# A change to a kernel

A Trainium2 kernel in Tile. Each change is traced through the code before it is run; then its result is given, and at the end why.

## The inputs

From the reference program:

~~~python
D_MODEL = 1024
BATCH = 1
SEQ = 256
DEPTH = 1
EPS = 1e-6
CONV_WIDTH = 4
N_BRANCHES = 3
GMLP_WIDTH = D_MODEL
GMLP_GROUPS = 8
GMLP_GROUP_DIM = GMLP_WIDTH // GMLP_GROUPS
GMLP_CHUNK = 128
LRU_WIDTH = D_MODEL
LRU_HEADS = 8
LRU_HEAD_DIM = LRU_WIDTH // LRU_HEADS
LRU_C = 8.0
SSD_WIDTH = D_MODEL
SSD_HEAD_DIM = 64
SSD_HEADS = SSD_WIDTH // SSD_HEAD_DIM
SSD_GROUPS = 4
SSD_HEADS_PER_GROUP = SSD_HEADS // SSD_GROUPS
SSD_STATE = 128
SSD_CHUNK = 128
SSD_CONV_DIM = SSD_WIDTH + 2 * SSD_GROUPS * SSD_STATE
MLP_HIDDEN = 4 * D_MODEL
GMLP_IN = 2 * GMLP_WIDTH
LRU_IN = 2 * LRU_WIDTH
SSD_IN = SSD_WIDTH + SSD_CONV_DIM + SSD_HEADS
GATE_IN = N_BRANCHES * D_MODEL
D_IN = GMLP_IN + LRU_IN + SSD_IN + GATE_IN
SPLIT_POINTS = (GMLP_IN,
                GMLP_IN + LRU_IN,
                GMLP_IN + LRU_IN + SSD_WIDTH,
                GMLP_IN + LRU_IN + SSD_WIDTH + SSD_CONV_DIM,
                GMLP_IN + LRU_IN + SSD_IN)
HEAD_DIM = 64
ATT_HEADS = 8
D_FF = 2816
def setup_inputs(seed=0):
    out = dict(first_inputs(seed))
    for name, value in second_inputs(seed + 1).items():
        if name != "x":
            out[name + "_2"] = value
    return out
def setup_inputs(seed=0):
    import zlib
    import numpy as np
    out = dict(_drawn_inputs(seed))
    spreads = {}
    factors = {'lru_b_r': 8.0,
     'lru_b_i': 6.653,
     'rwkv_w2_2': 2.798,
     'rwkv_k_k_2': 2.768,
     'rwkv_lnx_w_2': 3.679,
     'rwkv_lnx_b_2': 22.2,
     'ffn2_post_g_2': 3.543,
     'attn_out_g_2': 2.824,
     'rwkv_r_k_2': 2.892}
    for name, (base, spread) in spreads.items():
        noise = np.random.default_rng([zlib.crc32(name.encode()), seed]).standard_normal(out[name].shape)
        drawn = base * np.exp(spread * noise) if base else spread * noise
        out[name] = __import__('jax').numpy.asarray(drawn.astype(out[name].dtype))
    for name, factor in factors.items():
        out[name] = (out[name] * factor).astype(out[name].dtype)
    return out
~~~

## The kernel

This version passes the check below. Parts that the changes do not touch are left out, as marked.

~~~python
import itertools
import numpy as np
from contextlib import ExitStack
import concourse.bass as bass
import concourse.tile as tile
from concourse import mybir
from concourse.masks import make_identity
from concourse._compat import with_exitstack
F = mybir.dt.float32
R = mybir.dt.float32r
I32 = mybir.dt.int32
AF = mybir.ActivationFunctionType
OP = mybir.AluOpType
P = 128
S = 256
D = 1024
HEAD = (("t", "tp"), ("tmp", "tm"))
BETWEEN = "dddd" + "A" + "wwwww" + "0000" + "wwwww" + "B" + "wwwwwwwwww" + "tttttttt" + "11" + "tt" + "11"
class Core:
    def __init__(self, ctx, tc, slots=26, wraw=2, wsp=5):
        self.tc = tc
        self.nc = nc = tc.nc
        pool = lambda name, bufs: ctx.enter_context(tc.tile_pool(name=name, bufs=bufs))
# ... lines 24 to 26 left out
        self.bp = pool("bp", slots)
        self.sp = pool("sp", 1)
        self.dp = ctx.enter_context(tc.tile_pool(name="dp", bufs=1, space=bass.MemoryType.DRAM))
        self.ps = ctx.enter_context(tc.tile_pool(name="ps", bufs=4, space=bass.MemoryType.PSUM))
# ... lines 31 to 37 left out
    def const(self, shape, name, dtype=F):
        return self.cp.tile(shape, dtype, name=name)
    def psum(self, name="b", tag="b"):
        self.n += 1
        return self.ps.tile([P, 512], F, tag=tag, name=f"{name}_{self.n}")
    def m4(self, shape, name, dtype=F):
        self.n += 1
        return self.bp.tile(shape, dtype, tag="m4", name=f"{name}_{self.n}")
    def m2(self, shape, name, dtype=F):
        self.n += 1
        return self.sp.tile(shape, dtype, tag="m2", name=f"{name}_{self.n}", bufs=8)
    def m1(self, shape, name, dtype=F):
        self.n += 1
        return self.sp.tile(shape, dtype, tag="m1", name=f"{name}_{self.n}", bufs=7)
    def sm(self, shape, name, dtype=F):
        self.n += 1
        return self.sp.tile(shape, dtype, tag="sm", name=f"{name}_{self.n}", bufs=16)
    def fpair(self, name, dtype=F):
        return [self.m4([P, 4, S], f"{name}{i}", dtype) for i in range(2)]
    def fhl(self, name):
        return self.fpair(name + "h", R), self.fpair(name + "l", R)
    def plan(self, chunks):
        self.chunks += chunks
    def take(self, *spec):
        if self.taken == len(self.chunks):
            self.chunks.append(spec)
            self.record.append(spec)
        want = self.chunks[self.taken]
        assert want[0].tensor.name == spec[0].tensor.name and want[1:5] == spec[1:5], (want, spec)
        self.taken += 1
        while len(self.loaded) < min(self.taken + self.ahead, len(self.chunks)):
            self.load()
        self.finish()
        out, self.loaded[self.taken - 1] = self.loaded[self.taken - 1], None
        return out
    def load(self):
        self.finish()
        out = []
        self.loading = self.wstream(out, *self.chunks[len(self.loaded)])
        self.loaded.append(out)
        next(self.loading)
    def step(self):
        next(self.loading, None)
    def finish(self):
        for _ in self.loading:
            pass
    def wstream(self, out, w, r0, kt, c0, ncol, opts=""):
# ... lines 85 to 87 left out
        raw = self.wrawp.tile([P, kt, ncol], F, tag="raw", name=f"raw_{n}")
        nc.sync.dma_start(raw, w[r0:r0 + kt * P, c0:c0 + ncol].rearrange("(k p) n -> p k n", p=P))
        yield
        for j in range(kt * ncol // 1024):
# ... lines 92 to 98 left out
            else:
                hi, lo = [self.wspp.tile(shp, R, tag=f"w{t}", name=f"w{t}_{n}_{j}") for t in ("hi", "lo")]
# ... lines 101 to 105 left out
    def mm_f(self, out, w, x, m=P):
        nc = self.nc
        wh, wl = w
        xh, xl = x
        for k in range(8):
            a = wh[:, k, :m]
            bh, bl = xh[k // 4][:, k % 4, :], xl[k // 4][:, k % 4, :]
            nc.tensor.matmul(out, a, bh, start=k == 0, stop=False)
            nc.tensor.matmul(out, a, bl, start=False, stop=False)
            nc.tensor.matmul(out, wl[:, k, :m], bh, start=False, stop=k == 7)
    def mm_t(self, out, ah, al, w, k, c0, n, start, stop):
        nc = self.nc
        wh, wl = w
        nc.tensor.matmul(out, ah, wh[:, k, c0:c0 + n], start=start, stop=False)
        nc.tensor.matmul(out, ah, wl[:, k, c0:c0 + n], start=False, stop=False)
        nc.tensor.matmul(out, al, wh[:, k, c0:c0 + n], start=False, stop=stop)
    def split(self, hi, lo, src, eng=None):
        nc = self.nc
        nc.scalar.activation(hi, src, AF.Copy)
        (eng or nc.vector).tensor_tensor(lo, src, hi.bitcast(F), op=OP.subtract)
    def bcast(self, vec, n=D):
        g = self.m4([P, n], "gain")
        self.nc.sync.dma_start(g, bass.AP(tensor=vec.tensor, offset=vec.offset, ap=[[0, P], [1, n]]))
        return g
    def units_f(self, w, c0, x, width=256, opts=""):
        units = self.take(w, 0, 8, c0, width, opts)
        for j in range(width // P):
            ps = self.psum("pf")[:, :S]
            self.mm_f(ps, units[j], x)
            yield j, ps
    def proj_f(self, w, c0, x, then, width=256):
        units = self.take(w, 0, 8, c0, width)
        ps = self.psum("pf")
        for j in range(width // P):
            self.mm_f(ps[:, j * S:(j + 1) * S], units[j], x)
        then(ps)
# ... lines 142 to 144 left out
        def products(tok, i, u, units):
            ts = slice(tok * P, (tok + 1) * P)
            for k in (2 * u, 2 * u + 1):
                self.mm_t(out[tok], xh[i][:, k, ts], xl[i][:, k, ts], units[u], k % 2, 0, 512,
                          i == 0 and k == 0, i == 1 and k == 3)
# ... lines 150 to 162 left out
    def proj_t(self, w, c0, x, then):
        ps = []
        for _ in self.units_t(w, c0, x, ps):
            pass
        for tok in range(2):
            then(ps[tok], tok)
    def junk(self, n):
        self.n += 1
        return self.sp.tile([P, n], mybir.dt.bfloat16, tag="m2", name=f"junk_{self.n}", bufs=8)
    def rstd_of(self, ss, n, eps, cols=1):
        nc = self.nc
        r = self.sm([P, cols], "rstd")
        nc.vector.tensor_scalar(r, ss, 1.0 / n, eps, op0=OP.mult, op1=OP.add)
        nc.gpsimd.tensor_tensor(r, r, self.neghalf[:, :cols], op=OP.pow)
        return r
    def sumsq(self, src, n=D):
        ss = self.sm([P, 1], "ss")
        self.nc.scalar.activation(self.junk(n), src, AF.Square, accum_out=ss)
        return ss
    def turned(self, src, q):
        tp = self.psum("tp")
        for i in range(4):
            self.nc.tensor.transpose(tp[:, i * P:(i + 1) * P], src[:, (q * 4 + i) * P:(q * 4 + i + 1) * P], self.ident)
        return tp
    def turned_split(self, tp, x, tok, q):
        ts = slice(tok * P, (tok + 1) * P)
        self.split(x[0][q][:, :, ts], x[1][q][:, :, ts], tp.rearrange("p (k t) -> p k t", t=P))
    def transposed(self, src, x, tok):
        for q in range(2):
            self.turned_split(self.turned(src, q), x, tok, q)
    def rstd2(self, ss):
        s = self.sm([P, 1], "s1")
        self.nc.vector.tensor_tensor(s, ss[:, 0:1], ss[:, 1:2], op=OP.add)
        return self.rstd_of(s, D, 1e-6)
    def squares(self, src):
        ss = self.sm([P, 2], "ss")
        for c in range(2):
            self.nc.scalar.activation(self.junk(512), src[c], AF.Square, accum_out=ss[:, c:c + 1])
            yield ss
    def scaled_x(self, h, r, gain, x, tok):
        xn = self.m4([P, D], "xn")
        tps = []
        for q in range(2):
            qs = slice(q * 512, (q + 1) * 512)
            self.nc.vector.scalar_tensor_tensor(xn[:, qs], h[:, qs], r, gain[:, qs], op0=OP.mult, op1=OP.mult)
            tps.append(self.turned(xn, q))
            yield
        for q in range(2):
            self.turned_split(tps[q], x, tok, q)
            yield
    def norm_x(self, h, gain, x, tok):
        for ss in self.squares([h[:, :512], h[:, 512:]]):
            yield
        r = self.rstd2(ss)
        yield
        yield from self.scaled_x(h, r, gain, x, tok)
    def norm_f(self, h, gain):
        x = self.fhl("x")
        for tok in range(2):
            for _ in self.norm_x(h[tok], gain, x, tok):
                pass
        return x
# ... lines 225 to 243 left out
    def weights(self, n):
        n += self.taken
        while len(self.loaded) < min(n, len(self.chunks)):
            self.load()
            yield
            for _ in self.loading:
                yield
    def between(self, after, acc, downs, head=None):
        gens = {"0": after.steps(0, acc[0]), "1": after.steps(1, acc[1]), "d": downs, "w": self.weights(4)}
        if head:
            gens["t"], gens["u"] = head(after.x, 0), head(after.x, 1)
        for c in BETWEEN.replace("A", "0" * after.pre_steps).replace("B", "1" * after.pre_steps):
            next(gens.get(c, iter(())), None)
        for c in "d01tu":
            for _ in gens.get(c, ()):
                pass
class Ffn:
# ... lines 261 to 273 left out
    def up_chunk(self, j, i, opts):
        w = self.ups[i % len(self.ups)]
        return w, 0, 8, (j if self.glu else 2 * j + i) * 256, 256, opts
    def plan(self):
        out = []
        for j in range(self.groups):
            out += [self.up_chunk(j, i, HEAD[j][i]) for i in range(2)]
        for kind, s in self.seq:
            if kind == "U":
                out += [(w, 0, 8, s * 256, 256, "") for w in self.ups]
            else:
                out.append((self.wd, s * 256, 2, 0, 1024, "m" if s >= self.n - self.keep else ""))
        return out
    def hidden(self, s):
        t = self.act[s] = self.k.m4([P, 4, S], f"act{s}", R)
        return t
# ... lines 290 to 315 left out
    def turn(self):
# ... lines 317 to 323 left out
        for b in range(width // P):
            nc.tensor.transpose(tp[:, b * P:(b + 1) * P], sg[:, b * P:(b + 1) * P], k.ident)
        for i, s in enumerate(self.heads[j]):
            t = self.hidden(s) if tok == 0 else self.act[s]
            k.split(t[:, :2, ts], t[:, 2:, ts], tp[:, i * 256:(i + 1) * 256].rearrange("p (k t) -> p k t", t=P))
    def up(self, s, x):
        k, nc = self.k, self.k.nc
        ps = []
# ... lines 332 to 346 left out
    def down(self, s, d, tok):
        ts = slice(tok * P, (tok + 1) * P)
        a = self.act[s]
        for c in range(2):
            for k in range(2):
                self.k.mm_t(self.acc[tok][c], a[:, k, ts], a[:, 2 + k, ts], d[k], 0, c * 512, 512,
                            s == 0 and k == 0, s == self.n - 1 and k == 1)
# ... lines 354 to 374 left out
    def tail(self):
        for s, d in self.kept:
            self.down(s, d, 1)
            yield
class Residual:
    def __init__(self, core, h, post, factor=1.0, pre=None, plan=(), also=None):
        self.k, self.h, self.post, self.factor, self.pre, self.plan, self.also = core, h, post, factor, pre, plan, also
        self.pre_steps = 5 if post is None else 8
    def load(self):
        k = self.k
        k.plan(self.plan)
        if self.also:
            self.also()
        self.gpost = None if self.post is None else k.bcast(self.post)
        if self.pre is not None:
            self.gpre, self.x = k.bcast(self.pre), k.fhl("x")
    def steps(self, tok, acc):
        k = self.k
        yield from k.added(self.h[tok], acc, self.gpost, self.factor)
        if self.pre is not None:
            yield from k.norm_x(self.h[tok], self.gpre, self.x, tok)
# ... lines 396 to 402 left out
XO = "h"
PLAN1 = []
class Block1:
    def load_params(self, specs, name, pool):
# ... lines 407 to 409 left out
        out = pool.tile([P, ng * P], F, name=name)
# ... lines 411 to 413 left out
        at = 0
# ... lines 415 to 429 left out
    def softplus(self, x, p, n):
# ... lines 431 to 433 left out
        nc.scalar.activation(e, x, AF.Abs)
        nc.scalar.activation(e, e, AF.Exp, scale=-1.0)
        nc.vector.tensor_scalar(s, e, 2.0, None, op0=OP.add)
        nc.vector.reciprocal(s, s)
# ... lines 438 to 445 left out
    def conv(self, ps, dst, fb, wcol, bcol, nb):
        nc = self.nc
        pr = self.par
        tap = lambda k: pr[:, wcol + k * nb + fb:wcol + k * nb + fb + 1]
        nc.scalar.activation(dst, ps, AF.Identity, scale=tap(3), bias=pr[:, bcol + fb:bcol + fb + 1])
        for k in (2, 1, 0):
            d = 3 - k
            nc.vector.scalar_tensor_tensor(dst[:, d:], ps[:, :S - d], tap(k), dst[:, d:], op0=OP.mult, op1=OP.add)
    def block1(self, h, a, nxt):
        with self.tc.tile_pool(name="b1p", bufs=1) as self.b1:
            return self.block1_in(h, a, nxt)
    def block1_in(self, h, a, nxt):
# ... lines 458 to 462 left out
        for _ in PLAN1[:2]:
# ... lines 464 to 467 left out
        for _ in self.norm_x(h[0], gain, x, 0):
            pass
        second = self.norm_x(h[1], gain, x, 1)
        for _ in range(3):
            next(second)
        v = self.gmlp_v(a, x, second)
        for _ in range(5):
            next(v)
        self.par, self.col = self.load_params(specs, "par1", self.b1)
        self.causal = self.b1.tile([P, P], F, name="causal")
# ... lines 478 to 493 left out
        after = Residual(self, h, None, pre=a["norm_mlp_g"], plan=mlp.plan())
# ... lines 495 to 497 left out
        def products(tok):
            ts = slice(tok * P, (tok + 1) * P)
            for i in range(2):
                for n in range(2):
                    if tok == 0:
                        self.ahead = 1 if i * n == 0 else 0
                        units[i, n] = self.take(a["w_out"], i * 512, 4, n * 512, 512, "m" if i else "")
                    for k in range(4):
                        self.mm_t(acc[tok][n], mg[0][i][:, k, ts], mg[1][i][:, k, ts], units[i, n][k // 2], k % 2, 0, 512,
                                  i == 0 and k == 0, i == 1 and k == 3)
                    yield
        for _ in products(0):
# ... lines 510 to 515 left out
    def ssd(self, a, x):
# ... lines 517 to 528 left out
        dskip = self.b1.tile([P, 16], F, name="dskip")
# ... lines 530 to 546 left out
        csd = self.dp.tile([16, S], F, name="csd")
        nc.sync.dma_start(csd, cs)
        def stream_xbc(dst, chunks):
            for ch in chunks:
                for j, ps in self.units_f(w_in, 5120 + ch * 256, x, opts=XO):
                    d = dst[:, (2 * ch) % 4 + j]
                    self.conv(ps, d, 2 * ch + j, col["scw"], col["scb"], 16)
                    sg = self.m2([P, S], "sg")
                    nc.scalar.activation(sg, d, AF.Sigmoid)
                    nc.gpsimd.tensor_tensor(d, d, sg, op=OP.mult)
                    yield
# ... lines 558 to 561 left out
        tp = self.psum("dtT")
        for i, src in enumerate((dt, cs)):
            for c in range(2):
                nc.tensor.transpose(tp[:, (i * 2 + c) * 16:(i * 2 + c + 1) * 16], src[:, c * P:(c + 1) * P],
                                    self.ident[:16, :16])
        dcT = self.b1.tile([P, 4, 16], F, name="dcT")
        nc.vector.tensor_copy(dcT, tp[:, :64].rearrange("p (a h) -> p a h", h=16))
        dtT, csT = dcT[:, 0:2], dcT[:, 2:4]
        ecs = self.b1.tile([P, 16], F, name="ecs")
# ... lines 571 to 576 left out
        wst = self.b1.tile([P, 16], F, name="wst")
# ... lines 578 to 595 left out
        def by_token(q):
            hs = slice(q * 8, q * 8 + 8)
            hb = lambda t: t[:, hs].unsqueeze(2).to_broadcast([P, 8, 64])
            for c in range(2):
                tp = self.psum("xt")
                for i in range(4):
                    nc.tensor.transpose(tp[:, i * P:(i + 1) * P], xsF[q][:, i, c * P:(c + 1) * P], self.ident)
                nc.scalar.activation(xsT[c][:, hs], v512(tp), AF.Copy)
                nc.gpsimd.tensor_tensor(xdt[c][:, hs], xsT[c][:, hs], hb(dtT[:, c]), op=OP.mult)
            nc.vector.tensor_tensor(xw[:, hs], xsT[0][:, hs], hb(wst), op=OP.mult)
            for c in range(2):
                nc.gpsimd.tensor_tensor(xsT[c][:, hs], xsT[c][:, hs], hb(dskip), op=OP.mult)
        def states(q):
            sp = self.psum("st")
            for j in range(2):
                g = 2 * q + j
                nc.tensor.matmul(sp[:, j * 256:(j + 1) * 256], bT[:, g * P:(g + 1) * P],
                                 xw[:, g * 4:g * 4 + 4].rearrange("p h d -> p (h d)"), start=True, stop=True)
            nc.scalar.activation(st[:, q * 8:q * 8 + 8], v512(sp), AF.Copy)
        yield from stream_xbc(xsF[0], (0, 1))
        for i, _ in enumerate(stream_xbc(xsF[1], (2, 3))):
            yield
            if i == 0:
# ... lines 619 to 672 left out
    def ssd_z(self, a, x, ys):
        nc = self.nc
        z = [self.m4([P, D], f"z{c}") for c in range(2)]
        for n in range(2):
# ... lines 677 to 679 left out
            for tok in range(2):
                zv = z[tok][:, n * 512:(n + 1) * 512]
                nc.scalar.activation(zv, ps[tok], AF.Sigmoid)
                nc.vector.tensor_tensor(zv, ps[tok], zv, op=OP.mult)
            if n == 0:
# ... lines 685 to 702 left out
    def lru(self, a, x, ys):
# ... lines 704 to 708 left out
        c8 = self.b1.tile([P, 8], F, name="c8")
        nc.vector.tensor_scalar(c8, lam, 8.0, None, op0=OP.mult)
        wg = [self.m4([P, 8, P], f"wri{i}") for i in range(2)]
        for i, nm in enumerate(("lru_w_r", "lru_w_i")):
            nc.sync.dma_start(wg[i], a[nm].rearrange("h i j -> i h j"))
        xc = self.fpair("xc")
        for fb in range(0, 8, 2):
            for j, ps in self.units_f(w_in, 2048 + fb * P, x, opts=XO):
                self.conv(ps, xc[fb // 4][:, fb % 4 + j], fb + j, col["lcw"], col["lcb"], 8)
                yield
        rg = self.fpair("rg")
        ig = self.fpair("ig")
        for q in range(2):
            for e in range(2):
                for dst, i, b in ((rg[q], 0, "br"), (ig[q], 1, "bi")):
# ... lines 724 to 727 left out
                    for j in range(2):
                        k = col[b] + 4 * q + 2 * e + j
                        nc.scalar.activation(dst[:, 2 * e + j], ps[:, j * S:(j + 1) * S], AF.Sigmoid, bias=par[:, k:k + 1])
                yield
            nc.gpsimd.tensor_tensor(rg[q], rg[q], c8[:, 4 * q:4 * q + 4].unsqueeze(2).to_broadcast([P, 4, S]), op=OP.mult)
# ... lines 733 to 738 left out
        for q in range(2):
            nc.scalar.activation(rg[q], rg[q], AF.Exp, scale=-1.0)
            nc.scalar.activation(den[q], rg[q], AF.Square)
            nc.vector.scalar_tensor_tensor(den[q], den[q], 1.0, tau[q], op0=OP.add, op1=OP.mult)
# ... lines 743 to 755 left out
    def lru_gate(self, a, x):
        gt = self.gt = self.fpair("gt")
        for fb in range(0, 8, 2):
            for j, ps in self.units_f(a["w_in"], 3072 + fb * P, x):
                self.nc.scalar.activation(gt[fb // 4][:, fb % 4 + j], ps, AF.Gelu_apprx_tanh)
                yield
    def gmlp_v(self, a, x, second):
# ... lines 763 to 776 left out
        lnb = self.bcast(a["gmlp_ln_b"])
        bs = self.bcast(a["gmlp_b_s"])
        for c in range(2):
            bst = self.sm([P, 2, 6], "bst")
# ... lines 781 to 792 left out
        for q in range(2):
# ... lines 794 to 798 left out
            yield
        bsv = bs.rearrange("p (g t) -> p g t", t=P)
        mixed = self.mixed = self.fpair("mixed")
        for q in range(2):
# ... lines 803 to 810 left out
    def gmlp_u(self, a, x, ys):
        nc = self.nc
        ya = ys["a"] = self.fhl("ya")
        for q in range(2):
            u = self.m4([P, 4, S], "u")
            for ch in range(2):
                for j, ps in self.units_f(a["w_in"], (2 * q + ch) * 256, x):
                    b = 2 * ch + j
                    self.last_gelu = nc.scalar.activation(u[:, b], ps, AF.Gelu_apprx_tanh)
                    nc.gpsimd.tensor_tensor(u[:, b], self.mixed[q][:, b], u[:, b], op=OP.mult)
                    self.split(ya[0][q][:, b], ya[1][q][:, b], u[:, b])
                    yield
    def merge(self, a, x, ys, out):
        nc = self.nc
        col, par, w_in = self.col, self.par, a["w_in"]
        merged = self.fpair("merged")
        for n, br in enumerate("acb"):
            b = "abc".index(br)
            gts = self.fpair("gate")
            for ch in range(4):
                for j, ps in self.units_f(w_in, 7184 + b * 1024 + ch * 256, x):
                    fb = 2 * ch + j
                    k = col["bg"] + b * 8 + fb
                    nc.scalar.activation(gts[fb // 4][:, fb % 4], ps, AF.Sigmoid, bias=par[:, k:k + 1])
                    yield
            if n == 2:
                mg = self.fhl("mg")
                out.append(mg)
            for ch in range(4):
                for j, ps in self.units_f(a["w_branch_" + br], ch * 256, ys[br]):
                    fb = 2 * ch + j
                    m, g = merged[fb // 4][:, fb % 4], gts[fb // 4][:, fb % 4]
# ... lines 843 to 850 left out
class BlockEnd:
    def __init__(self, core, h, fin, pre, plan):
        self.k, self.h, self.fin, self.pre, self.plan = core, h, fin, pre, plan
        self.pre_steps = 3
    def load(self):
        k = self.k
        k.plan(self.plan)
        self.gfin, self.gpre, self.x = k.bcast(self.fin), k.bcast(self.pre), k.fhl("x")
    def steps(self, tok, acc):
        k, h = self.k, self.h[tok]
        nc = k.nc
        ss = [k.sm([P, 2], "ss") for _ in range(2)]
        for c, _ in enumerate(k.added(h, acc)):
            hv = h[:, c * 512:(c + 1) * 512]
            nc.scalar.activation(k.junk(512), hv, AF.Square, accum_out=ss[0][:, c:c + 1])
            nc.vector.tensor_tensor(hv, hv, self.gfin[:, c * 512:(c + 1) * 512], op=OP.mult)
            nc.scalar.activation(k.junk(512), hv, AF.Square, accum_out=ss[1][:, c:c + 1])
            yield
        t, r = k.sm([P, 2], "t"), k.sm([P, 2], "r")
        for i in range(2):
            nc.vector.tensor_tensor(t[:, i:i + 1], ss[i][:, 0:1], ss[i][:, 1:2], op=OP.add)
        nc.vector.tensor_scalar(t, t, 1.0 / D, None, op0=OP.mult)
        nc.vector.tensor_scalar(t[:, 0:1], t[:, 0:1], 1e-6, None, op0=OP.add)
        nc.vector.reciprocal(r[:, 0:1], t[:, 0:1])
        nc.vector.tensor_scalar(t[:, 1:2], t[:, 1:2], r[:, 0:1], 1e-6, op0=OP.mult, op1=OP.add)
        nc.gpsimd.tensor_tensor(r, t, k.neghalf[:, :2], op=OP.pow)
        both = k.sm([P, 1], "both")
        nc.vector.tensor_tensor(both, r[:, 0:1], r[:, 1:2], op=OP.mult)
        yield
        yield from k.scaled_x(h, both, self.gpre, self.x, tok)
        nc.gpsimd.tensor_scalar(h, h, r[:, 0:1], None, op0=OP.mult)
NEG = -1e30
CH = 64
NC = S // CH
ORDER = """
rr rrrr rr r rr r
p r p r p r p r
p a p a p a p a
r b b
a rr a rr a a b b
a r a r a r a a r a
a a a a a a a a a a a a a
r aaaaaaaaaaaaaaaa
oooooooo
rrrr
r o r o r o r o r o r o r o r o r r
"""
class Block2:
    def mix_plan(self, w, wo):
        return [(w, i * 512, 4, 1024, 512, "m" if i == 0 else "") for i in range(2)] + [
            (w, 0, 8, c, n, "h") for c, n in ((3072, 256), (2048, 256), (2304, 256), (1536, 256), (1792, 256),
                                              (2560, 256), (2816, 256))] + [
            (w, i * 512, 4, 0, 512, "h") for i in range(2)] + [(w, 0, 8, 3328, 128, "")] + [
            (w, i * 512, 4, 512, 512, "h") for i in range(2)] + [
            (wo, i * 512, 4, n * 512, 512, "mp" if i else "p") for i in range(2) for n in range(2)]
    def mix_setup(self, a):
        nc = self.nc
        self.wm = a["w_in"]
        self.par2 = self.load_params(
            [("mp", a["rwkv_mu_prev"], 15), ("mn", a["rwkv_mu_next"], 15), ("w0", a["rwkv_w0"], 8), ("a0", a["rwkv_a0"], 8),
             ("kk", a["rwkv_k_k"], 4), ("ka", a["rwkv_k_a"], 4), ("rk", a["rwkv_r_k"], 4), ("lw", a["rwkv_lnx_w"], 4),
             ("lb", a["rwkv_lnx_b"], 4)], "par2", self.mp)
        self.masks = self.rwkv_masks()
        self.rope = self.mt([P, 2, 2, 64], "rope")
        nc.sync.dma_start(self.rope, a["rope"].rearrange("c (t p) d -> p c t d", p=P))
        self.identr = self.mt([P, P], "identr", R)
        nc.gpsimd.tensor_copy(self.identr, self.ident)
    def mix_head(self, x, tok):
        ts = slice(tok * P, (tok + 1) * P)
        ps = self.psum("va")
        if tok == 0:
            self.vu = []
        for i in range(2):
            if tok == 0:
                self.vu.append(self.take(self.wm, i * 512, 4, 1024, 512))
            for u in range(2):
                for k in (2 * u, 2 * u + 1):
                    self.mm_t(ps, x[0][i][:, k, ts], x[1][i][:, k, ts], self.vu[i][u], k % 2, 0, 512,
                              i == 0 and k == 0, i == 1 and k == 3)
                yield
        if tok == 0:
            self.va = self.m4([P, 2, 512], "va")
        self.nc.scalar.activation(self.va[:, tok], ps, AF.Copy)
# ... lines 934 to 949 left out
    def products(self, i, n, tok, units, mix, acc):
        ts = slice(tok * P, (tok + 1) * P)
        if i == 0:
            acc[tok][n] = self.psum("mo", "a")
        for k in range(4):
            self.mm_t(acc[tok][n], mix[0][i][:, k, ts], mix[1][i][:, k, ts], units[k // 2], k % 2, 0, 512,
                      i == 0 and k == 0, i == 1 and k == 3)
            yield
    def w_out(self, w, mix, acc, after):
        for n in range(2):
            units = self.take(w, 0, 4, n * 512, 512)
            for tok in range(2):
                yield from self.products(0, n, tok, units, mix, acc)
        after.load()
        self.last_units = []
        for n in range(2):
            self.ahead = 1 - n
            self.last_units.append(self.take(w, 512, 4, n * 512, 512))
            yield from self.products(1, n, 0, self.last_units[n], mix, acc)
    def w_out_last(self, mix, acc):
        for n in range(2):
            for _ in self.products(1, n, 1, self.last_units[n], mix, acc):
                pass
            yield
    def mt(self, shape, name, dtype=F):
        return self.mp.tile(shape, dtype, name=name)
    def attention(self, a, x, mix):
        qkv = yield from self.att_proj(a, x)
        yield from self.att_mix(a, qkv, mix)
    def att_proj(self, a, x):
# ... lines 980 to 983 left out
        for i in range(2):
            T = self.m4([P, 4, S], "qkT"[i:i + 1] + "T")
# ... lines 986 to 999 left out
            def turn(i, q, tok):
                tp = self.psum("qt", "a")
                for b in range(4):
                    nc.tensor.transpose(tp[:, b * P:(b + 1) * P], q[:, b * P:(b + 1) * P], self.ident)
                nc.scalar.activation(qkT[i][:, :, tok * P:(tok + 1) * P], tp.rearrange("p (b t) -> p b t", t=P), AF.Copy,
                                     scale=0.125 if i == 0 else 1.0)
            ps = []
            for u, _ in enumerate(self.units_t(w, i * 512, x, ps)):
                if i == 1 and u == 0:
                    for tok in range(2):
# ... lines 1010 to 1015 left out
        raw = self.m2([P, 2, S], "mraw")
# ... lines 1017 to 1021 left out
    def att_mix(self, a, qkv, mix):
# ... lines 1023 to 1030 left out
        def scores(u):
# ... lines 1032 to 1047 left out
            for j in range(2):
                hd = 2 * (2 * bp + j) + e
                nc.scalar.activation(p[:, j], s3[:, j], AF.Exp, bias=mx[:, j:j + 1], accum_out=den[qt][:, hd:hd + 1])
            work[u] = p
        def turn(u):
            p = work[u]
            tp = self.psum("pT", "a")
            for j in range(2):
                for kt in range(2):
                    nc.tensor.transpose(tp[:, (2 * j + kt) * P:(2 * j + kt + 1) * P], p[:, j, kt * P:(kt + 1) * P], self.ident)
            pT = work[u] = self.m2([P, 2, 2, P], "pT")
            nc.scalar.activation(pT, tp.rearrange("p (j k t) -> p j k t", j=2, k=2), AF.Copy)
        def values(u):
            qt, bp, e = u // 4, u // 2 % 2, u % 2
            for j in range(2):
                hd = 2 * (2 * bp + j) + e
                for kt in range(2):
                    nc.tensor.matmul(o[qt][:, hd * 64:(hd + 1) * 64], work[u][:, j, kt], v[:, kt, hd * 64:(hd + 1) * 64],
                                     start=kt == 0, stop=kt == 1)
# ... lines 1067 to 1081 left out
        def given(qt, on):
            if qt == 0:
                for j in range(2):
                    mix[j][0] = self.m4([P, 4, S], f"mix{j}0", R)
            tp = self.psum("oT", "a")
            for b in range(4):
                nc.tensor.transpose(tp[:, b * P:(b + 1) * P], on[:, b * P:(b + 1) * P], self.ident)
            ts = slice(qt * P, (qt + 1) * P)
            self.split(mix[0][0][:, :, ts], mix[1][0][:, :, ts], tp.rearrange("p (b t) -> p b t", t=P))
        on = [None, None]
# ... lines 1092 to 1106 left out
        on[1] = normed(1)
# ... lines 1108 to 1110 left out
    def by_head(self, sq):
        ps = self.psum("hs")
        for b in range(4):
            self.nc.tensor.matmul(ps[:8, :S], self.masks["sel"][:, b], sq[:, b], start=b == 0, stop=b == 3)
        return ps[:8, :S]
    def to_heads(self, v8):
        out = []
        for q in range(2):
            ps = self.psum("hb")
            for j in range(2):
                self.nc.tensor.matmul(ps[:, j * S:(j + 1) * S], self.masks["selT"][:, 2 * q + j], v8, start=True, stop=True)
            out.append(ps)
        return out
    def rwkv(self, a, x, mix, gens):
        nc = self.nc
        w = a["w_in"]
        par, col = self.par2
        masks = self.masks
        lora = self.m4([P, 2, 512], "lora")
        nc.sync.dma_start(lora[:, 0], a["rwkv_w2"].rearrange("d r c -> (d r) c"))
        nc.sync.dma_start(lora[:, 1], a["rwkv_a2"].rearrange("d r c -> (d r) c"))
        pc = lambda key, i: par[:, col[key] + i:col[key] + i + 1]
        c0 = self.sm([P, 16], "c0")
        nc.vector.tensor_tensor(c0[:, :15], par[:, col["mp"]:col["mp"] + 15], par[:, col["mn"]:col["mn"] + 15], op=OP.add)
        nc.vector.tensor_scalar(c0[:, :15], c0[:, :15], -1.0, 1.0, op0=OP.mult, op1=OP.add)
        ka1 = self.sm([P, 4], "ka1")
        nc.vector.tensor_scalar(ka1, par[:, col["ka"]:col["ka"] + 4], -1.0, 1.0, op0=OP.mult, op1=OP.add)
        rkh = self.mt([P, 4, P], "rkh")
        for b in range(4):
            nc.gpsimd.tensor_scalar(rkh[:, b], masks["heads"], pc("rk", b), 0.5, op0=OP.mult, op1=OP.mult)
        def shift(ps, dst, fb):
            nc.scalar.activation(dst, ps, AF.Copy, scale=c0[:, fb:fb + 1])
            nc.vector.scalar_tensor_tensor(dst[:, 1:], ps[:, :S - 1], pc("mp", fb), dst[:, 1:], op0=OP.mult, op1=OP.add)
            nc.vector.scalar_tensor_tensor(dst[:, :S - 1], ps[:, 1:], pc("mn", fb), dst[:, :S - 1], op0=OP.mult, op1=OP.add)
        u = self.m2([P, 2, S], "u")
        gd = self.m1([P, S], "gd")
        for j, ps in self.units_f(w, 1536 + 1536, x):
            shift(ps, u[:, j], 12 + j)
            if j == 0:
                nc.scalar.activation(u[:, 0], u[:, 0], AF.Tanh)
            yield
        r, k, v = [self.m4([P, 4, S], "rkv"[i]) for i in range(3)]
        def stream(i, dst, ch):
            for j, ps in self.units_f(w, 1536 + i * 512 + ch * 256, x):
                shift(ps, dst[:, 2 * ch + j], 4 * i + 2 * ch + j)
                yield
        yield from stream(1, k, 0)
        yield from stream(1, k, 1)
        sig = [self.m4([P, 4, S], f"w0{d}") for d in range(2)]
        ia = [self.m4([P, 4, S], f"a0{d}") for d in range(2)]
        def lora_mm(kind, q):
            lst, key = ((sig, "w0"), (ia, "a0"))[kind]
            ps = [self.psum("lo", "a") for _ in range(2)]
            for j in range(2):
                b = 2 * q + j
                for d in range(2):
                    ds = slice(64 * d, 64 * d + 64)
                    nc.tensor.matmul(ps[d][:, j * S:(j + 1) * S], lora[ds, kind, b * P:(b + 1) * P], u[ds, kind, :],
                                     start=True, stop=True)
            for d in range(2):
                for j in range(2):
                    b = 2 * q + j
                    nc.scalar.activation(lst[d][:, b], ps[d][:, j * S:(j + 1) * S], AF.Sigmoid, bias=pc(key, 4 * d + b))
        sq = self.m4([P, 4, S], "sq")
        for b in range(4):
            nc.scalar.activation(sq[:, b], k[:, b], AF.Square, scale=pc("kk", b))
        for i, _ in enumerate(stream(0, r, 0)):
            lora_mm(0, i)
            yield
        n8 = self.m1([8, S], "n8")
        nc.scalar.activation(n8, self.by_head(sq), AF.Sqrt)
        nc.vector.tensor_scalar(n8, n8, 1e-12, None, op0=OP.max)
        nc.vector.reciprocal(n8, n8)
        yield
        for i, _ in enumerate(stream(0, r, 1)):
            lora_mm(1, i)
            yield
        kk = sq
        for q, ps in enumerate(self.to_heads(n8)):
            for j in range(2):
                b = 2 * q + j
                nc.vector.scalar_tensor_tensor(kk[:, b], k[:, b], pc("kk", b), ps[:, j * S:(j + 1) * S],
                                               op0=OP.mult, op1=OP.mult)
        KR = [[self.m4([P, 2, NC, 2, CH], f"KR{d}{q}") for q in range(2)] for d in range(2)]
        BK = [None, None]
        WC = self.mt([P, 2, 4, NC], "WC")
        ksum = self.m4([P, 4, S], "ksum")
        EXC = float(np.exp(-0.5))
        c5 = lambda t: t.rearrange("p b (c s) -> p b c s", s=CH)
        fl = lambda t, q: t[:, 2 * q:2 * q + 2].rearrange("p b t -> p (b t)")
        def prep(d):
            BK[d] = [self.m4([P, 2, NC, 2, CH], f"BK{d}{q}") for q in range(2)]
            cs = self.m4([P, 4, S], "cs")
            rv = slice(None) if d == 0 else slice(None, None, -1)
            for b in range(4):
                nc.vector.tensor_tensor_scan(cs[:, b, rv], masks["first"][d][:, rv], sig[d][:, b, rv], 0.0,
                                             op0=OP.mult, op1=OP.add)
            em = sig[d]
            nc.scalar.activation(em, cs, AF.Exp, scale=EXC)
            nc.scalar.activation(cs, cs, AF.Exp, scale=-EXC)
            ep = cs
            last = CH - 1 if d == 0 else 0
            nc.vector.tensor_copy(WC[:, d], c5(ep)[:, :, :, last])
            yield
            ab = self.m4([P, 4, S], "ab")
            nc.gpsimd.tensor_tensor(ab, kk, ia[d], op=OP.mult)
            kd = ia[d]
            for b in range(4):
                nc.vector.tensor_scalar(kd[:, b], kd[:, b], pc("ka", b), ka1[:, b:b + 1], op0=OP.mult, op1=OP.add)
            nc.vector.tensor_tensor(kd, kd, k, op=OP.mult)
            yield
            for q in range(2):
                bs = slice(2 * q, 2 * q + 2)
                for e in range(2):
                    es = slice(64 * e, 64 * e + 64)
                    nc.vector.tensor_tensor(BK[d][q][es, :, :, e], c5(ab)[es, bs], c5(em)[es, bs], op=OP.mult)
                    nc.vector.tensor_tensor(BK[d][q][es, :, :, 1 - e], c5(kd)[es, bs], c5(em)[es, bs], op=OP.mult)
                kr = KR[d][q]
                if d == 0:
                    cur, prv, edge = slice(1, CH), slice(0, CH - 1), slice(0, 1)
                else:
                    cur, prv, edge = slice(0, CH - 1), slice(1, CH), slice(CH - 1, CH)
                nc.vector.scalar_tensor_tensor(kr[:, :, :, 0, cur].rearrange("p b c s -> p (b c) s"),
                                               c5(kk)[:, bs, :, cur].rearrange("p b c s -> p (b c) s"), -1.0,
                                               c5(ep)[:, bs, :, prv].rearrange("p b c s -> p (b c) s"), op0=OP.mult, op1=OP.mult)
                nc.vector.tensor_scalar(kr[:, :, :, 0, edge], c5(kk)[:, bs, :, edge], -1.0, None, op0=OP.mult)
                nc.vector.tensor_tensor(kr[:, :, :, 1], c5(r)[:, bs], c5(ep)[:, bs], op=OP.mult)
                if q == 0:
                    yield
            if d == 0:
                nc.gpsimd.tensor_copy(ksum, kd)
            else:
                nc.gpsimd.tensor_tensor(ksum, ksum, kd, op=OP.add)
            yield
        def values():
            g2 = self.m2([P, 512], "g2")
            nc.sync.dma_start(g2, a["rwkv_g2"])
            for d in range(2):
                UV[d] = [self.m4([P, 4, NC, CH], f"UV{d}{e}") for e in range(2)]
            vc = self.m4([P, 4, S], "vc")
            vx = self.m2([P, 4, 2, CH], "vx")
            for q in range(2):
                ps = self.psum("mv")
                nc.tensor.matmul(ps, masks["mean"], fl(v, q), start=True, stop=True)
                nc.vector.tensor_tensor(fl(vc, q), fl(v, q), ps, op=OP.subtract)
            yield
            nc.scalar.activation(vx[:, :, 0], vc[:, :, S - CH:], AF.Copy)
            nc.scalar.activation(vx[:, :, 1], vc[:, :, :CH], AF.Copy)
            for lo, hi, win in ((0, 1, lambda b: vc[:, b, :P]), (2, 3, lambda b: vc[:, b, P:]), (1, 2, lambda b: vc[:, b, CH:CH + P]),
                                (3, 0, lambda b: vx[:, b].rearrange("p o s -> p (o s)"))):
                tp = self.psum("vT")
                for b in range(4):
                    nc.tensor.transpose(tp[:, b * P:(b + 1) * P], win(b), self.ident)
                t4 = tp.rearrange("p (b e d) -> p b e d", e=2, d=64)
                for d in range(2):
                    f = (lambda o, i: nc.scalar.activation(o, i, AF.Copy)) if d == 0 else nc.vector.tensor_copy
                    f(UV[d][0][64:, :, hi], t4[64:, :, 0])
                    f(UV[d][1][:64, :, lo], t4[:64, :, 1])
            yield
            nc.gpsimd.tensor_tensor(ksum, ksum, r, op=OP.mult)
            for q in range(2):
                ps = self.psum("bo")
                for j in range(2):
                    nc.tensor.matmul(ps[:, j * S:(j + 1) * S], rkh[:, 2 * q + j], ksum[:, 2 * q + j], start=True, stop=True)
                nc.vector.tensor_tensor(fl(bon, q), ps, fl(v, q), op=OP.mult)
            yield
            for q in range(2):
                ps = self.psum("g")
                for j in range(2):
                    b = 2 * q + j
                    nc.tensor.matmul(ps[:, j * S:(j + 1) * S], g2[:, b * P:(b + 1) * P], gd, start=True, stop=True)
                for j in range(2):
                    b = 2 * q + j
                    pj = ps[:, j * S:(j + 1) * S]
                    nc.scalar.activation(ga[:, b], pj, AF.Copy, scale=pc("lw", b))
                    nc.vector.scalar_tensor_tensor(bon[:, b], bon[:, b], pc("lb", b), pj, op0=OP.add, op1=OP.mult)
            yield
        UV = [[None, None], [None, None]]
        ga, bon = v, ksum
        gens["p"] = itertools.chain(prep(0), prep(1))
        gens["b"] = values()
        yield
        yield from stream(2, v, 0)
        yield from stream(2, v, 1)
        for _, ps in self.units_f(w, 1536 + 1792, x, 128):
            shift(ps, gd, 14)
            nc.scalar.activation(gd, gd, AF.Sigmoid)
            yield
        GR = [[None, None], [None, None]]
        BKt = [[None, None], [None, None]]
        PV = [None, None]
        MT = self.wspp.tile([P, 32, 32], F, tag="whi", name="MT")
        MO = [self.m2([P, 16, 32], f"MO{d}") for d in range(2)]
        def gramm(d):
            pv = PV[d] = self.m4([P, 4, NC, CH], f"PV{d}")
            for q in range(2):
                gk = self.m4([P, 2, 2, NC, CH], "GK")
                gr = GR[d][q] = self.m4([P, 2, 2, NC, CH], f"GR{d}{q}")
                bkt = BKt[d][q] = self.m4([P, 2, 2, NC, CH], f"BKt{d}{q}")
                for j in range(2):
                    for e in range(2):
                        es = slice(64 * e, 64 * e + 64)
                        ps = self.psum("gr")
                        tp = self.psum("bkT")
                        lh = [BK[d][q][es, j, c].rearrange("p a s -> p (a s)") for c in range(NC)]
                        for c in range(NC):
                            nc.tensor.matmul(ps[:, c * P:(c + 1) * P], lh[c], KR[d][q][es, j, c].rearrange("p a s -> p (a s)"),
                                             start=True, stop=True)
                        for c in range(NC):
                            nc.tensor.transpose(tp[:, c * 64:(c + 1) * 64], lh[c], self.ident[es, es])
                        for i, G in enumerate((gk, gr)):
                            nc.vector.tensor_tensor(G[:, j, e], ps.rearrange("p (c a s) -> p c a s", a=2, s=CH)[:, :, i],
                                                    masks["gram"][:, d, i * CH:(i + 1) * CH].unsqueeze(1).to_broadcast([P, NC, CH]),
                                                    op=OP.mult)
                        nc.scalar.activation(bkt[:, j, e], tp[:, :S].rearrange("p (c k) -> p c k", k=CH), AF.Copy)
                    if j == 0:
                        yield
                for e in range(2):
# ... lines 1329 to 1349 left out
        XT = yield from self.inverse(MT, MO)
        ST = [[self.mt([P, 4, CH], f"S{d}{i}") if i else None for i in range(NC)] for d in range(2)]
        for step in range(NC):
            cs = (step, NC - 1 - step)
            rsb = [None, None]
            if step:
                for d, c in enumerate(cs):
                    ps = self.psum("R")
                    for b in range(4):
# ... lines 1359 to 1365 left out
                yield
            for d, c in enumerate(cs):
                ps = self.psum("U")
                for b in range(4):
# ... lines 1370 to 1381 left out
            if step == NC - 1:
                break
            for d, c in enumerate(cs):
                ps = self.psum("S")
                for b in range(4):
# ... lines 1387 to 1427 left out
        nc.vector.reciprocal(n8, n8)
        for q, ps in enumerate(self.to_heads(n8)):
            nc.vector.tensor_tensor(fl(y, q), ps, fl(ga, q), op=OP.mult)
            nc.vector.tensor_tensor(fl(y, q), fl(y, q), fl(bon, q), op=OP.add)
            bs = slice(2 * q, 2 * q + 2)
            self.split(mix[0][1][:, bs], mix[1][1][:, bs], y[:, bs])
    def rwkv_masks(self):
        nc = self.nc
# ... lines 1436 to 1468 left out
    def inverse(self, MT, MO):
# ... lines 1470 to 1474 left out
        N = self.wspp.tile([P, 32, 32], F, tag="wlo", name="N")
        nc.vector.transpose(N, MT.rearrange("p n f -> p f n"))
        X = self.wspp.tile([P, 32, 32], F, tag="whi", name="X")
# ... lines 1478 to 1486 left out
        A, B = N, X
# ... lines 1488 to 1493 left out
        for d in range(2):
# ... lines 1495 to 1502 left out
            Z = self.m2([P, 16, 32], f"Zm{d}")
            for e in range(2):
                nc.scalar.activation(Z[half(e, tb)], ps[half(e, tb)], AF.Copy)
            XT = self.m4([P, 16, CH], f"XT{d}")
# ... lines 1507 to 1525 left out
def tile_kernel(ctx, tc, a, out):
# ... lines 1527 to 1535 left out
    with tc.manual_schedule(engines={mybir.EngineType.PE}):
        x = k.block1(h, a, ffn[0])
        with tc.tile_pool(name="mixp", bufs=1) as k.mp:
# ... lines 1539 to 1550 left out
def shape_constants():
    pos = np.arange(S, dtype=np.float32)
    inv = np.float32(10000.0) ** (-np.arange(0, 64, 2, dtype=np.float32) / np.float32(64))
    ang = pos[:, None] * inv[None]
    c, s = np.cos(ang), np.sin(ang)
    rope = np.stack([np.concatenate([c, c], 1), np.concatenate([-s, s], 1)]).astype(np.float32)
    i = np.arange(S)
    df = np.abs(i[:, None] - i[None])
    m = (df <= 64).astype(np.float32) + (df % 4 == 0) + (df % 16 == 0)
    return rope, np.where(m > 0, np.log(np.maximum(m, 1)), NEG).astype(np.float32)
def kernel(**inputs):
# ... lines 1562 to 1573 left out
    for name, v in arrays.items():
        key = f"in_{name}_dram"
        aps[name] = nc.dram_tensor(key, v.shape, _mybir.dt.from_np(v.dtype), kind="ExternalInput").ap()
        feed[key] = v
    out = nc.dram_tensor("out_0_dram", (S, D), _mybir.dt.float32, kind="ExternalOutput").ap()
# ... lines 1579 to 1583 left out
~~~

## The check

Each version is built for the chip and then run in the instruction-level simulator with its race detector on. The run must end, and the outputs must be finite and agree with the reference within bounds. A version can fail by a data race, a semaphore race, a deadlock, NaN or inf, wrong values, a read of memory that it has not written, or a refusal by the build. The simulator fills memory that was never written with NaN and refuses most reads of bytes that still belong to an earlier tile. Tile gives a tile its slot at its first write; tiles of one tag take their slots in the order in which the code first writes them, while other ready work may be reordered; a deadlock over slots is found when the kernel is built. The race detector takes semaphore waits and drains, with what follows from them, as order. Queue order serves between TensorE's matmuls and transposes, except in the row-tile case below; on another engine it does not order a compute instruction's write after an earlier compute instruction's read, whatever the distance. It also counts as data races, when nothing orders them, two engines on one PSUM bank and 32-partition quadrant, reads included; two matmuls from different row tiles of one tiling mode into one bank and quadrant; and two Pool instructions in which different Q7 cores both read or both write the same 16 partitions, the cores being counted from each operand's start partition. A wait on an engine's compute instruction covers its earlier compute instructions. Most reads of SBUF or PSUM bytes last written under another tensor's name are refused, padding included.

## Change 1, to the kernel above

~~~diff
--- before.py
+++ after.py
@@ -883,14 +883,11 @@
 CH = 64
 NC = S // CH
 ORDER = """
-rr rrrr rr r rr r
-p r p r p r p r
-p a p a p a p a
-r b b
-a rr a rr a a b b
-a r a r a r a a r a
-a a a a a a a a a a a a a
-r aaaaaaaaaaaaaaaa
+rrr rrrr rr rr r p r
+p r p r p r r
+p a p a p a p a b b
+rr a rr a rr a a b b rr
+a r aaaaaaaaaaaaaaaaaaaaaaaaaaaa
 oooooooo
 rrrr
 r o r o r o r o r o r o r o r o r r
@@ -898,9 +895,9 @@
 class Block2:
     def mix_plan(self, w, wo):
         return [(w, i * 512, 4, 1024, 512, "m" if i == 0 else "") for i in range(2)] + [
-            (w, 0, 8, c, n, "h") for c, n in ((3072, 256), (2048, 256), (2304, 256), (1536, 256), (1792, 256),
+            (w, 0, 8, c, n, "h") for c, n in ((3072, 256), (3328, 128), (2048, 256), (2304, 256), (1536, 256), (1792, 256),
                                               (2560, 256), (2816, 256))] + [
-            (w, i * 512, 4, 0, 512, "h") for i in range(2)] + [(w, 0, 8, 3328, 128, "")] + [
+            (w, i * 512, 4, 0, 512, "h") for i in range(2)] + [
             (w, i * 512, 4, 512, 512, "h") for i in range(2)] + [
             (wo, i * 512, 4, n * 512, 512, "mp" if i else "p") for i in range(2) for n in range(2)]
     def mix_setup(self, a):
@@ -1149,6 +1146,10 @@
             if j == 0:
                 nc.scalar.activation(u[:, 0], u[:, 0], AF.Tanh)
             yield
+        for _, ps in self.units_f(w, 1536 + 1792, x, 128):
+            shift(ps, gd, 14)
+            nc.scalar.activation(gd, gd, AF.Sigmoid)
+            yield
         r, k, v = [self.m4([P, 4, S], "rkv"[i]) for i in range(3)]
         def stream(i, dst, ch):
             for j, ps in self.units_f(w, 1536 + i * 512 + ch * 256, x):
@@ -1177,14 +1178,14 @@
         for i, _ in enumerate(stream(0, r, 0)):
             lora_mm(0, i)
             yield
+        for i, _ in enumerate(stream(0, r, 1)):
+            lora_mm(1, i)
+            yield
         n8 = self.m1([8, S], "n8")
         nc.scalar.activation(n8, self.by_head(sq), AF.Sqrt)
         nc.vector.tensor_scalar(n8, n8, 1e-12, None, op0=OP.max)
         nc.vector.reciprocal(n8, n8)
         yield
-        for i, _ in enumerate(stream(0, r, 1)):
-            lora_mm(1, i)
-            yield
         kk = sq
         for q, ps in enumerate(self.to_heads(n8)):
             for j in range(2):
@@ -1194,7 +1195,7 @@
         KR = [[self.m4([P, 2, NC, 2, CH], f"KR{d}{q}") for q in range(2)] for d in range(2)]
         BK = [None, None]
         WC = self.mt([P, 2, 4, NC], "WC")
-        ksum = self.m4([P, 4, S], "ksum")
+        ksum = ia[0]
         EXC = float(np.exp(-0.5))
         c5 = lambda t: t.rearrange("p b (c s) -> p b c s", s=CH)
         fl = lambda t, q: t[:, 2 * q:2 * q + 2].rearrange("p b t -> p (b t)")
@@ -1216,7 +1217,7 @@
             nc.gpsimd.tensor_tensor(ab, kk, ia[d], op=OP.mult)
             kd = ia[d]
             for b in range(4):
-                nc.vector.tensor_scalar(kd[:, b], kd[:, b], pc("ka", b), ka1[:, b:b + 1], op0=OP.mult, op1=OP.add)
+                nc.scalar.activation(kd[:, b], kd[:, b], AF.Identity, scale=pc("ka", b), bias=ka1[:, b:b + 1])
             nc.vector.tensor_tensor(kd, kd, k, op=OP.mult)
             yield
             for q in range(2):
@@ -1234,13 +1235,11 @@
                                                c5(kk)[:, bs, :, cur].rearrange("p b c s -> p (b c) s"), -1.0,
                                                c5(ep)[:, bs, :, prv].rearrange("p b c s -> p (b c) s"), op0=OP.mult, op1=OP.mult)
                 nc.vector.tensor_scalar(kr[:, :, :, 0, edge], c5(kk)[:, bs, :, edge], -1.0, None, op0=OP.mult)
-                nc.vector.tensor_tensor(kr[:, :, :, 1], c5(r)[:, bs], c5(ep)[:, bs], op=OP.mult)
+                nc.gpsimd.tensor_tensor(kr[:, :, :, 1], c5(r)[:, bs], c5(ep)[:, bs], op=OP.mult)
                 if q == 0:
                     yield
-            if d == 0:
-                nc.gpsimd.tensor_copy(ksum, kd)
-            else:
-                nc.gpsimd.tensor_tensor(ksum, ksum, kd, op=OP.add)
+            if d == 1:
+                nc.gpsimd.tensor_tensor(ia[0], ia[0], kd, op=OP.add)
             yield
         def values():
             g2 = self.m2([P, 512], "g2")
@@ -1292,10 +1291,6 @@
         yield
         yield from stream(2, v, 0)
         yield from stream(2, v, 1)
-        for _, ps in self.units_f(w, 1536 + 1792, x, 128):
-            shift(ps, gd, 14)
-            nc.scalar.activation(gd, gd, AF.Sigmoid)
-            yield
         GR = [[None, None], [None, None]]
         BKt = [[None, None], [None, None]]
         PV = [None, None]
~~~

### Trace

**Step 1. The diff in order.**
- `ORDER`: the r, p, a, b interleave is rewritten up to `oooooooo`.
- `mix_plan`: chunk `(3328, 128)` moves from behind the two `(0, 512)` chunks to second of the "h" list, and its option goes from `""` to `"h"`.
- `rwkv`: the `gd` loop moves up behind the `u` loop (tag m1, PSUM tag b).
- `stream(0, r, 1)` with `lora_mm(1, i)` moves in front of the `n8` block, and the `yield` of `n8` stays.
- `ksum = ia[0]` replaces an m4 tile.
- The `kd` affine goes from vector `tensor_scalar` to `scalar.activation(Identity)`.
- The `kr[:, :, :, 1]` product goes to gpsimd.
- The copy into `ksum` goes; for d == 1, `ia[0] += kd`.
- The old `gd` loop is removed.

**Step 2. Do the takes meet the plan in order?** `take` asserts `want[1:5] == spec[1:5]`, that is r0, kt, c0 and ncol, so the option is not compared. rwkv now takes 3072/256, 3328/128 (1536 + 1792 = 3328), 2048, 2304 (k), 1536, 1792 (r), 2560, 2816 (v). The plan lists the same eight. Attention's 0 and 512 chunks follow. The first `a` of `ORDER` stands in its third line, and the last v take comes earlier (step 3). The order agrees. For the 128-wide chunk `kt * ncol // 1024` = 1 unit, and `units_f` reads `units[0]` only. What "h" does in `wstream` is left out.

**Step 3. Counting the yields of rwkv.** Before the change: u 2, k 4 (6), r0 2 (8), n8 1 (9), r1 2 (11), the bare `yield` behind `gens["b"] = values()` 1 (12). The old first line `rr rrrr rr r rr r` has 2+4+2+1+2+1 = 12 letters, group for group, so the first `p` came right after `gens["p"]` was set.

After the change: u 2, gd 1 (3), k 4 (7), r0 2 (9), r1 2 (11), n8 1 (12), setup 1 (13), v 4 (17). The new first line `rrr rrrr rr rr r p r` has 3+4+2+2+1 = 12 r, then `p`, then the thirteenth r. The twelfth resume stops at the `yield` behind `nc.vector.reciprocal(n8, n8)`. The assignment `gens["p"] = itertools.chain(prep(0), prep(1))` lies in the thirteenth. So this `p` comes before its generator exists.

**Step 4. Could an unseen first resume shift the count?** The driver `mix2` is left out. The new lines hold 13 + 4 = 17 r before the first `rr a`, which equals setup plus v, and the four `rr` groups of line 4 then suit four (d, q) rounds of `gramm`. The old groups also match with no extra resume. The printed text therefore points to a count starting at zero.

**Step 5. What does the early `p` do?** Either the lookup fails with a missing key while the kernel is built, or it is a no-op, as `next(gens.get(c, iter(())), None)` is in the printed `between`. Which one `mix2` uses is not shown.

**Step 6. Running the p letters in the no-op case.** `prep(d)` has four yields: behind the WC copy, behind `kd`, behind q == 0, and at the end. The two calls need eight resumes. The old text had 4 + 4 = 8. The new text has 1 (lost) + 3 in line 2 + 4 in line 3, so seven take effect.
- Resumes 1 to 4 finish prep(0).
- Resume 5 makes `BK[1]`, both tiles, and writes `cs` and WC for d = 1.
- Resume 6 makes `ab` and `kd`.
- Resume 7 writes `BK[1][0]` and `KR[1][0]`, then stops at `if q == 0: yield`.

Resume 8 would write `BK[1][1]` and `KR[1][1]` and do `ia[0] += kd`. No further `p` is in `ORDER`. Lines 4 onward hold only r, a, b and o.

**Step 7. Who reads those bytes?** `gramm(1)` with q = 1 builds `lh = [BK[d][q][es, j, c]...]` and issues a matmul with `lh[c]` and `KR[d][q][es, j, c]`, then `transpose(..., lh[c], ...)`. These are the first reads of `BK[1][1]` and `KR[1][1]`, and no write under those names has been issued. A later drain of "p" would come behind the reads in program order. Tile orders accesses by what has been traced, so it cannot supply the missing write. A lost `+= kd` would also change the bonus term, since `values` multiplies `ksum` by r in its third resume, but that comes second to unwritten operands.

**Step 8. Remaining places.**
- `ksum = ia[0]`: prep(1) uses `ia[1]` as its `kd`. `BK[0]` reads `ia[0]` before the add, and Tile tracks this as ordinary read then write. `bon` is the same tile under the same name, so no stale name arises.
- `kd` on ScalarE: by the Trainium skill's ScalarE page ACTIVATE computes func(scale·in + bias), with scale and bias as per-partition pointers allowed. `pc("ka", b)` and `ka1[:, b:b+1]` are `[P, 1]` in SBUF, written earlier. The arithmetic is unchanged.
- `kr` on gpsimd: r, `ep` and `kr` are all in SBUF, so the engine's lack of a PSUM port is not met. All operands start at partition 0, so each Q7 core stays on its own 16 partitions.
- `gd` earlier: `shift` reads PSUM on scalar and vector with tracked dependencies, and its reader in `values` comes much later. It keeps its m1 tile longer; of that tag only `gd` and `n8` are printed, against 7 buffers.
- r1 before n8: `by_head(sq)` reads `sq`, complete before stream r0. `lora_mm(1, i)` needs `u`, `lora` and `par` only. Nothing depends on the old order.
- The m4 count falls by one, for `ksum`.

**Step 9. Forecast.** Every moved operand closes, the riskiest of them (`ksum` on `ia[0]`) by the line that adds only at d == 1. The schedule text does not close: its first `p` precedes `gens["p"]`, so prep is one resume short and `gramm(1)` at q = 1 reads `BK[1][1]` and `KR[1][1]` unwritten, on every schedule. A missing-key stop at the build is the other form, depending on the unseen driver. The read of unwritten tiles is the likelier first failure. An unseen handling in `mix2` is the only way to a pass.

Verdict before the run: it reads memory that it has not written, or goes out of bounds (chance of passing: 15 in 100).

### Result

The version deadlocked.

~~~text
DeadlockException: Deadlock detected!
Tile GK_762_8707 (needed by I-8720, InstTensorTensor from kernel.py::1317) is waiting for a slot of tag 'm4' of pool 'bp' (bufs=26); all of that tag's slots are held by BK01_706_8266, BK10_719_8453, BKt00_746_8593, GR00_745_8592, KR00_701_8260, KR01_702_8261, KR10_703_8262, PV0_743_8590, UV00_729_8537, UV01_730_8538, UV10_731_8539, UV11_732_8540, a00_680_8062, a01_681_8063, ab_722_8475, cs_721_8455, qT_715_8428, r_669_7925, sq_682_8064, v_671_7927, va_655_7769, w01_679_8061, xh0_600_7429, xh1_601_7430, xl0_602_7431, xl1_603_7432.
Tile whi_787_1_8884 (needed by I-8886, InstActivation from kernel.py::101) is waiting for a slot of tag 'whi' of pool 'wsp' (bufs=5); all of that tag's slots are held by MT_8587, whi_723_1_8488, whi_759_0_8675, whi_759_1_8679, whi_787_0_8880.
Tile gr_769_8736 (needed by I-8738, InstMatmult from kernel.py::1312) is waiting for a slot of tag 'b' of pool 'ps' (bufs=4); all of that tag's slots are held by bkT_766_8711, bkT_768_8724, gr_765_8710, gr_767_8723.
Tile raw_882_9548 (needed by I-9549, InstDMACopy from kernel.py::89) is waiting for a slot of tag 'raw' of pool 'wraw' (bufs=2); all of that tag's slots are held by raw_787_8878, raw_869_9328.
If the tiles on a line above must be live at the same time, raise bufs= for their tag or give some of them another tag.
  line 1574, in kernel: with _tile.TileContext(nc) as tc:
~~~

## Trying a fix

Step 6 found it: `KR11` and `BK11` are missing among the 26 holders, while `ab_722`, `cs_721`, `w01`, `a01` and `sq` wait for resume 8, so `GK_762` gets no slot. The `p` must follow setup. Line 4 also runs round three before `x` and `r` die: 24 held plus three.

~~~diff
--- before.py
+++ after.py
@@ -884,8 +884,8 @@
 NC = S // CH
 ORDER = """
-rrr rrrr rr rr r p r
+rrr rrrr rr rr r r p
 p r p r p r r
 p a p a p a p a b b
-rr a rr a rr a a b b rr
+rr a rr a a a b b rr rr
 a r aaaaaaaaaaaaaaaaaaaaaaaaaaaa
 oooooooo
~~~

Eight effective `p` complete prep before `b`. At `GK_762` the holders become 26 - 5 + 2 = 23, and GK, GR and BKt make exactly 26. Moving both `a` and both `b` ahead of round three likely frees four `x` tiles and `r`, as the old order did; with `kT` and PV1 about 24 are live. Risks are the exact fit, the earlier inverse beside attention, and fewer `a` letters than before; their consumers are partly left out. Chance of passing: 66 in 100.

The patched version passed the check.

The run confirms that both hunks together pass; it was not run on a chip. The thirteenth `r` before the first `p` cures the fault. Neither hunk was run alone, but up to `GK_762` the order differs only by the first, so that one removes the reported stall. Whether line 4 is needed stays open: "24 held plus three" rests on when `x` is released, which depends on left-out yields of `units_t`, so it was a guess. That hunk may add order that is not needed: it puts the third `gramm` round behind two `a` and both `b` of that line.

## Why change 1 failed

Tile keeps a slot until every traced accessor of its tile is done, and tiles of one tag are first written in program order. A request therefore cannot be met when every slot waits for an accessor that itself waits, directly or through other work, for that request or for a tile of the tag first written behind it. Here the lost `p` left over the half of `prep(1)` at q == 1. Its lines read `ab`, `cs`, `w01`, `a01` and `sq` and write `BK11` and `KR11`, whose first writes come behind that of `GK_762`. Before the change, the twelve `r` of the first line ended just behind the creation of `gens["p"]`, so no `p` was lost.

On a chip. The build stops while the instructions are being ordered, so no program exists and nothing reaches a chip.

The trace in hindsight. Steps 3 to 6 found the lost `p` and the seven resumes rightly. Steps 7 and 9 followed the wrong consequence: they went to `gramm(1)`, q = 1, and the "read of unwritten tiles", without asking whether the schedule reaches it. The stall is earlier, at `gramm(0)`, q = 1.

Step 8 wrote "The m4 count falls by one, for `ksum`" and closed space there. At the stall there is no such gain, since `ia[0]` holds the slot that `ksum` would have held. The step did not list which m4 tiles the parked half keeps. In the printed code `c5(ab)`, `c5(kd)`, `c5(em)`, `c5(kk)` and `c5(ep)` at q == 1 still need their tiles, against `slots=26`. Step 7 said truly that a later drain cannot supply the write, but it did not ask what the drained half keeps. That the five tiles are held at the stall shows that this half was traced behind `GK_762`; the lines of `mix2` that do so are left out.

The loss of `+= kd` that step 7 named does not occur in the patched version, whose eighth effective `p` runs it.

To carry over. When a string such as `ORDER` drives generators, count each letter's resumes against the yields and against the line that creates the generator. For a resume that comes late, list the slots its unrun part still holds and compare them with the next tiles of that tag, as well as asking what would be read unwritten.
